# A change to a kernel

A Trainium2 kernel in Tile for eight cores. Each change is traced through the code before it is run; then its result is given, and at the end why.

## The inputs

From the reference program:

~~~python
D_MODEL = 1024
BATCH = 1
SEQ = 512
DEPTH = 2
GRID_W = 64
CTX_LEN = 256
HEAD_DIM = 64
N_HEADS_A = 8
N_KV_A = 2
N_HEADS_B = 8
N_HEADS_C = 8
N_KV_C = 2
MIX_WIDTH = HEAD_DIM * (N_HEADS_A + N_HEADS_B + N_HEADS_C)
Q_BLOCK = 128
NB_ROWS = 8
NB_COLS = 16
WINDOW = 128
ROPE_THETA = 10000.0
EPS = 1e-6
IN_SIZES = (
    N_HEADS_A * HEAD_DIM, N_KV_A * HEAD_DIM, N_KV_A * HEAD_DIM,
    N_HEADS_B * HEAD_DIM, N_HEADS_B * HEAD_DIM, N_HEADS_B * HEAD_DIM,
    N_HEADS_C * HEAD_DIM, N_KV_C * HEAD_DIM, N_KV_C * HEAD_DIM,
    MIX_WIDTH,
)
IN_WIDTH = sum(IN_SIZES)
kernel_name = "hybrid_parallel_groups_flow_backbone"
_drawn_inputs = setup_float32
def setup_float32(seed: int = 0) -> dict:
    key = jax.random.key(0)
    ks = jax.random.split(key, 14)
    f32 = jnp.float32
    n_rel = (2 * NB_ROWS - 1, 2 * NB_COLS - 1)
    return {
        "x": jax.random.normal(ks[0], (BATCH, SEQ, D_MODEL), f32),
        "c": jax.random.normal(ks[1], (BATCH, D_MODEL), f32),
        "ctx": jax.random.normal(ks[2], (BATCH, CTX_LEN, D_MODEL), f32),
        "c_ctx": jax.random.normal(ks[3], (D_MODEL,), f32),
        "norm_w": 1.0 + 0.05 * jax.random.normal(ks[4], (DEPTH, D_MODEL), f32),
        "ada_w": jax.random.normal(ks[5], (DEPTH, D_MODEL, 3 * D_MODEL), f32) * D_MODEL ** -0.5,
        "ada_b": 0.02 * jax.random.normal(ks[6], (DEPTH, 3 * D_MODEL), f32),
        "w_in": jax.random.normal(ks[7], (DEPTH, D_MODEL, IN_WIDTH), f32) * D_MODEL ** -0.5,
        "w_out": jax.random.normal(ks[8], (DEPTH, MIX_WIDTH, D_MODEL), f32) * MIX_WIDTH ** -0.5,
        "q_norm_a": 1.0 + 0.05 * jax.random.normal(ks[9], (DEPTH, HEAD_DIM), f32),
        "k_norm_a": 1.0 + 0.05 * jax.random.normal(ks[10], (DEPTH, HEAD_DIM), f32),
        "rpb_b": 0.1 * jax.random.normal(ks[11], (DEPTH, N_HEADS_B) + n_rel, f32),
        "sink_c": 0.5 * jax.random.normal(ks[12], (DEPTH, N_HEADS_C), f32),
        "final_norm_w": 1.0 + 0.05 * jax.random.normal(ks[13], (D_MODEL,), f32),
    }
def setup_float32(seed=0):
    import zlib
    import numpy as np
    out = dict(_drawn_inputs(seed))
    spreads = {}
    factors = {'norm_w': 2.723,
     'ada_b': 2.702,
     'q_norm_a': 8.0,
     'k_norm_a': 8.0,
     'rpb_b': 8.0,
     'sink_c': 64.0}
    for name, (base, spread) in spreads.items():
        noise = np.random.default_rng([zlib.crc32(name.encode()), seed]).standard_normal(out[name].shape)
        drawn = base * np.exp(spread * noise) if base else spread * noise
        out[name] = __import__('jax').numpy.asarray(drawn.astype(out[name].dtype))
    for name, factor in factors.items():
        out[name] = (out[name] * factor).astype(out[name].dtype)
    return out
def setup_inputs():
    return {k: jnp.asarray(v).astype(jnp.bfloat16) for k, v in setup_float32(0).items()}
~~~

## The kernel

This version passes the check below. Parts that the changes do not touch are left out, as marked.

~~~python
import numpy as np
from concourse import mybir
import concourse.bass as bass
A = mybir.AluOpType
F = mybir.ActivationFunctionType
X = mybir.AxisListType.X
bf = mybir.dt.bfloat16
f16 = mybir.dt.float16
f32 = mybir.dt.float32
CORES = ("core_a", "core_b", "hbm")
G8 = [list(range(8))]
NEG = -1.0e30
def input_shard_spec():
    return {
# ... lines 15 to 17 left out
        "ada_b": (None, CORES),
# ... lines 19 to 21 left out
def _consts():
# ... lines 23 to 27 left out
    win = np.full((64, 64), NEG, np.float32)
# ... lines 29 to 32 left out
    mt = np.tile(win.T, (2, 1))
# ... lines 34 to 39 left out
    S = np.concatenate([-sin, sin], 1).reshape(4, 128, 64).transpose(1, 0, 2)
# ... lines 41 to 45 left out
class Buf:
    def __init__(self, tag, bufs, make):
        self.tag, self.bufs, self.make, self.t = tag, bufs, make, None
    def __call__(self):
        if self.t is None:
            self.t = self.make()
        return self.t
def _buf(key):
    k = key[0] if isinstance(key, tuple) else key
    return k if isinstance(k, Buf) else None
class Plan:
    LAT = 200.0
# ... lines 58 to 67 stand in the diff
        deps = [set() for _ in range(n)]
        wr, rd = {}, {}
        for i, (eng, dur, fn, r, w, at) in enumerate(self.tasks):
            for k in r:
                deps[i] |= set(wr.get(k, ())[-1:])
                rd.setdefault(k, []).append(i)
            for k in w:
                deps[i] |= set(wr.get(k, ())[-1:]) | set(rd.get(k, ()))
                wr.setdefault(k, []).append(i)
                rd[k] = []
            deps[i].discard(i)
        succ = [[] for _ in range(n)]
        for i in range(n):
            for d in deps[i]:
                succ[d].append(i)
        def lat(a, b):
            ea, eb = self.tasks[a][0], self.tasks[b][0]
            return self.SAME[ea] if ea == eb else (0.0 if "X" in (ea, eb) else self.LAT)
        prio = [0.0] * n
        for i in reversed(range(n)):
            prio[i] = self.tasks[i][1] + max((lat(i, j) + prio[j] for j in succ[i]), default=0.0)
        users = {}
        bufs = [set() for _ in range(n)]
        for i, t in enumerate(self.tasks):
            for k in t[3] + t[4]:
                b = _buf(k)
                if b is not None:
                    bufs[i].add(b)
                    users.setdefault(b, []).append(i)
        for b in users:
            users[b] = sorted(set(users[b]))
# ... lines 99 to 107 stand in the diff
                    if len(q) >= b.bufs:
                        old = q[-b.bufs]
                        if any(u not in done for u in users[old]):
                            return None
                        t = max([t] + [done[u] + (self.LAT if self.tasks[u][0] != self.tasks[i][0] else 0.0) for u in users[old]])
            return t
        alloc = set()
# ... lines 115 to 121 stand in the diff
                    continue
                eng = self.tasks[i][0]
                st = e if eng == "X" else max(e, free.get(eng, 0.0))
                seen.append((st, i))
                key = (st, -prio[i], i)
                if best is None or key < best[0]:
                    best = (key, i, st)
            assert best is not None, "no task can start"
            _, i, st = best
            eng, dur = self.tasks[i][0:2]
            if eng != "X":
                st0, lim = st, st + min(0.6 * dur, 250.0)
                for st2, j in seen:
                    if self.tasks[j][0] == eng and st2 < lim and prio[j] - (st2 - st0) > prio[i] - (st - st0):
                        i, st = j, st2
            left.discard(i)
            start[i], done[i] = st, st + self.tasks[i][1]
            free[self.tasks[i][0]] = done[i]
            for b in bufs[i]:
# ... lines 141 to 157 stand in the diff
    nc = tc.nc
    eye, small_np, cs_np = _consts()
    d_eye = nc.inline_tensor(eye, name="c_eye")
    d_small = nc.inline_tensor(small_np.astype(mybir.dt.np(bf)), name="c_small")
    d_cs = nc.inline_tensor(cs_np, name="c_cs")
    pools = []
    def pool(**kw):
        p = tc.sbuf_pool(**kw)
        pools.append(p)
        return p.__enter__()
    cst = pool(name="cst", bufs=1)
    wrk = pool(name="wrk", bufs=2)
    pp = tc.psum_pool(name="ps", bufs=1)
    ps = pp.__enter__()
    def bank(tag, name, dt=f32, shape=None):
        return ps.tile(shape or [128, 512], dt, name=name, tag=tag, bufs=2)
    def one(name="one", dt=f32, shape=None):
        return bank("one", name, dt, shape)
    V, S, P, T, D = nc.vector, nc.scalar, nc.gpsimd, nc.tensor, nc.sync
    def after(inst, dep):
        tc.add_manual_dep(inst.ins, dep.ins.name, mybir.DependencyInfo(mybir.DependencyClass.Sync, mybir.DependencyReason.DATA), reason="order")
    dum = cst.tile([1, 2], f32, name="dum")
# ... lines 180 to 200 stand in the diff
    pid = D.partition_id()
    W = [cst.tile([128, 8, 768], bf, name=f"W{l}", tag=f"w{l}") for l in range(2)]
    kv = pid // 4
    def load_w(l, part):
        src = ins["w_in"][l].rearrange("(c p) n -> p c n", p=128)
        r64, g64 = pid * 64, kv * 64
        offs = [r64, r64 + 2304, r64 + 768, g64 + 512, g64 + 2816, r64 + 1280,
# ... lines 208 to 214 stand in the diff
    smallc = cst.tile([128, 512], bf, name="smallc")
    anti, mq, mtr = smallc[:, 0:128], smallc[:, 128:192], smallc[:, 192:256]
    tri = smallc[:, 256:512].rearrange("p (a b) -> p a b", a=2)
# ... lines 218 to 223 stand in the diff
    def loads_after_hx(dep):
        ds = [D.dma_start(out=smallc[:], in_=d_small[:])]
        ds += load_bias(0)
        ds += load_w(0, range(6, 12))
        ds.append(D.dma_start(out=snk[:], in_=ins["sink_c"][:, :].rearrange("l o -> o l").broadcast_to([128, 2])))
# ... lines 229 to 235 stand in the diff
            after(d, dep)
    HB = [[cst.tile([128, 14, 64], bf, name=f"HB{l}{q}", tag=("hb1" if q else f"hb0{l}")) for q in range(2)] for l in range(1)]
    BT = [cst.tile([128, 14, 64], bf, name=f"BT{l}") for l in range(2)]
    def load_bias(l):
        ds = []
        if l == 1:
            HB.append([cst.tile([128, 14, 64], bf, name=f"HB{l}{q}", tag=("hb1" if q else f"hb0{l}")) for q in range(2)])
        for q in range(2):
            for h in range(2):
                d0 = (1 - h) if q == 0 else h
                v = d_stg[l]
                src = bass.AP(v.tensor, v.offset + 31 * d0, [(1, 64), (31, 14), (1, 64)])
                ds.append(D.dma_start(out=HB[l][q][64 * h:64 * h + 64, :, :], in_=src))
        return ds
    def mask_q(l):
        P.tensor_tensor(HB[l][0][:], HB[l][0][:], mq.unsqueeze(1).broadcast_to([128, 14, 64]), A.add)
    def mask_t(l):
        P.tensor_tensor(BT[l][:], HB[l][1][:, ::-1, ::-1], mtr.unsqueeze(1).broadcast_to([128, 14, 64]), A.add)
    WO = [cst.tile([128, 3, 4, 1024], bf, name=f"WO{l}", tag=f"wo{l}") for l in range(2)]
    def load_wo(l):
        w = ins["w_out"][l]
        return [D.dma_start(out=WO[l][:, i], in_=w[512 * i:512 * i + 512, :].rearrange("(p d) n -> p d n", p=128)) for i in (1, 0, 2)]
    mhalf = cst.tile([128, 4], f32, name="mhalf")
    P.memset(mhalf[:], -0.5)
    onesb = cst.tile([128, 128], bf, name="onesb")
    P.memset(onesb[:], 1.0)
    epsc = cst.tile([128, 1], f32, name="epsc")
    P.memset(epsc[:], 1e-6)
# ... lines 264 to 270 stand in the diff
    idb = cst.tile([128, 128], bf, name="idb")
    idh = cst.tile([128, 128], f16, name="idh")
    nbT = cst.tile([128, 22], f32, name="nbT")
    modall = [cst.tile([128, 8, 3, 2], f32, name=f"modall{l}") for l in range(2)]
    sx = [cst.tile([128, 8, 2], f32, name=f"sx{l}") for l in range(2)]
    def mod_mm(l, pm):
        for j in range(3):
            for c in range(8):
                T.matmul(pm[:, 4 * j:4 * j + 4], lhsT=ada[l][:, c, 128 * j:128 * j + 128], rhs=ch[:, c, :], start=(c == 0), stop=(c == 7))
    def mod_sum(l, pm, m1, m2):
        pmv = pm[:, 0:12].rearrange("p (j e v) -> p j e v", j=3, e=2)
        V.tensor_tensor(m1[:], pmv[:, :, 0, :], nbT[:, 16 + 3 * l:19 + 3 * l].unsqueeze(2).broadcast_to([128, 3, 2]), A.add)
        return V.tensor_tensor(m2[:], pmv[:, :, 1, :], m1[:], A.add)
    def mod_scale(l):
        ma = modall[l][:].rearrange("p r j v -> p (r j) v")
        return V.scalar_tensor_tensor(sx[l][:], ma[:, 8:16, :], 1.0, nbT[:, 8 * l:8 * l + 8].unsqueeze(2).broadcast_to([128, 8, 2]), A.add, A.mult)
# ... lines 287 to 289 left out
    def rope_a(l):
        for q in range(2):
            P.tensor_tensor(CW[:, :, q, 0, :], cs[:, 0], wq32[:, l, q, :].unsqueeze(1).broadcast_to([128, 4, 64]), A.mult)
            for hf in range(2):
                a, b = 32 * hf, 32 - 32 * hf
                P.tensor_tensor(SW[:, :, q, 0, a:a + 32], cs[:, 1, :, a:a + 32], wq32[:, l, q, b:b + 32].unsqueeze(1).broadcast_to([128, 4, 32]), A.mult)
    XT = cst.tile([128, 8, 96], f32, name="XT")
    hTx = cst.tile([128, 8, 64], f16, name="hTx")
    hTc = cst.tile([128, 8, 32], f16, name="hTc")
# ... lines 299 to 307 left out
    RU = [cst.tile([128, 4, 96], f16, name=f"RU{h}") for h in range(3)]
# ... lines 309 to 319 left out
    def bc(ap, shape):
        return ap.broadcast_to(shape)
    def psum(tag, dt=f32, shape=None):
        return Buf(tag, 2, lambda: bank(tag, tag, dt, shape))
    def sbuf(tag, bufs, shape, dt):
        return Buf(tag, bufs, lambda: wrk.tile(shape, dt, name=tag, tag=tag, bufs=bufs))
    cx, xx = slice(64, 96), slice(0, 64)
    def h4(hf):
        return slice(4 * hf, 4 * hf + 4)
    def table(add, func, r, w):
        add("ACT", 1400, lambda: S.activation(dum[:, 0:1], dum[:, 1:2], func), r, w)
    def inv_rms(add, v, r):
        sl = (xx, cx)[v]
        n = sl.stop - sl.start
        pr = psum("one")
# ... lines 335 to 350 stand in the diff
        add("DVE", 85, lambda: V.scalar_tensor_tensor(cf[:], sg[:], 1.0, cc2[:], A.add, A.mult), ["sg", "cc2"], ["cf"])
        add("DVE", 77, lambda: V.tensor_scalar(cf2[:], cf[:], 0.5, 0.0, A.mult, A.add), ["cf"], ["cf2"])
        add("DVE", 77, lambda: V.tensor_copy(ch[:, :, 0:2].rearrange("p c v -> p v c"), cf2[:]), ["cf2"], ["ch0"])
        add("DVE", 85, lambda: V.tensor_tensor(ch[:, :, 2:4].rearrange("p c v -> p v c"), cf2[:], ch[:, :, 0:2].rearrange("p c v -> p v c"), A.subtract), ["ch0"], ["ch"])
        add("DVE", 135, lambda: V.tensor_copy(idb[:], idf[:]), ["idf"], ["idb"])
        pt = psum("one", bf, [128, 1024])
        add("PE", 20, lambda: T.transpose(pt()[:, 0:22], nb[0:22, :], idb[0:22, 0:22]), ["nb", "idb"], [pt])
        add("DVE", 88, lambda: V.tensor_copy(nbT[:], pt()[:, 0:22]), [pt], ["nbT"])
        pm = psum("one")
        m1, m2 = wrk.tile([128, 3, 2], f32, name="m1", bufs=1), cst.tile([128, 3, 2], f32, name="m2_0")
        add("PE", 620, lambda: mod_mm(0, pm()), ["ada", "ch"], [pm])
# ... lines 362 to 365 left out
        add("POOL", 60, send_mod, ["m2"], ["tm"])
        add("X", 3400, None, ["tm"], ["modall"])
        add("DVE", 85, lambda: mod_scale(0), ["modall"], ["sx"])
        px = [psum("st", bf, [128, 4, 96]) for _ in range(2)]
        for hf in range(2):
            def tr(hf=hf):
                for c in range(4):
                    T.transpose(px[hf]()[:, c, :], xl[:, 512 * hf + 128 * c:512 * hf + 128 * c + 128], idb[0:96, 0:96])
            add("PE", 330, tr, ["xl", "idb"], [px[hf]])
            add("ACT", 412, lambda hf=hf: S.activation(sqt[:, h4(hf), :], px[hf]()[:], F.Square, scale=1.0 / 32), [px[hf]], [("sq", hf)])
            add("DVE", 465, lambda hf=hf: V.tensor_copy(XT[:, h4(hf), :], px[hf]()[:]), [px[hf]], [("X", hf), (px[hf], "e")])
        for v in (1, 0):
            inv_rms(add, v, [("sq", 0), ("sq", 1)])
        ma = modall[0][:].rearrange("p r j v -> p (r j) v")
        tmp = sbuf("scr", 3, [128, 8, 96], f32)
        tmp2 = sbuf("scr", 3, [128, 8, 96], f32)
        xs = [("X", 0), ("X", 1)]
        add("DVE", 332, lambda: V.tensor_tensor(tmp()[:, :, cx], XT[:, :, cx], bc(rsb[:, cx].unsqueeze(1), [128, 8, 32]), A.mult), xs + [("rs", 1)], [(tmp, 1)])
        add("DVE", 602, lambda: V.tensor_tensor(tmp()[:, :, xx], XT[:, :, xx], bc(rsb[:, xx].unsqueeze(1), [128, 8, 64]), A.mult), xs + [("rs", 0)], [(tmp, 0)])
        add("DVE", 332, lambda: V.tensor_tensor(tmp2()[:, :, cx], tmp()[:, :, cx], bc(sx[0][:, :, 1:2], [128, 8, 32]), A.mult), [(tmp, 1), "sx"], [(tmp2, 1)])
        add("DVE", 335, lambda: V.tensor_tensor(hTc[:], tmp2()[:, :, cx], bc(ma[:, 0:8, 1:2], [128, 8, 32]), A.add), [(tmp2, 1)], ["hTc"])
        for c in range(8):
            if c < 4:
                add("ACT", 333, lambda c=c: S.activation(hTx[:, c, :], tmp()[:, c, xx], F.Identity, bias=ma[:, c, 0:1], scale=sx[0][:, c, 0:1]), [(tmp, 0), "sx"], [("hTx", c)])
            else:
                add("DVE", 223, lambda c=c: V.tensor_scalar(hTx[:, c, :], tmp()[:, c, xx], sx[0][:, c, 0:1], ma[:, c, 0:1], A.mult, A.add), [(tmp, 0), "sx"], [("hTx", c)])
        def send(i, dst, src):
            cc.remote_dma_broadcast_einops(dst[:], src[:], remote_sem=cc.sems[i], repeat="R p c t -> S p c R t")
            cc.wait_inc(cc.sems[i], 16, acquire=[dst[:]])
        hx = [("hTx", c) for c in range(8)]
        add("POOL", 60, lambda: send(1, HC, hTc), ["hTc"], ["HC"])
        add("POOL", 60, lambda: send(2, HX, hTx), hx + ["HC"], ["HX"])
        add("X", 4500, None, ["HC"], ["end"])
        add("X", 1500, None, ["HX"], ["end2"])
        table(add, F.Exp, [("sd", 0), ("sd", 1)] + hx[0:4], ["exp"])
        g = ["HX", "cs", "wqk"]
        add("POOL", 336, lambda: P.tensor_copy(wq32[:], wqk[:]), g, ["wq32"])
        add("POOL", 336, lambda: P.tensor_copy(CW[:, :, 0, 1, :], cs[:, 0]), g, ["CWc"])
        add("POOL", 336, lambda: P.tensor_copy(CW[:, :, 1, 1, :], CW[:, :, 0, 1, :]), g + ["CWc"], ["CWd"])
# ... lines 405 to 411 stand in the diff
        add = pl.add
        full = l == 0
        w = 96 if full else 64
        hx, vgw, late = (3200, 8500, 12000) if full else (3200, 0, 0)
        qk, sbs = {}, {}
        def project(t, p, a, cb=None):
            first = None
            for c in range(8):
                m = T.matmul(p()[:, 0:384], lhsT=ht(t, c), rhs=W[l][:, c, a:a + 384], start=(c == 0), stop=(c == 7))
                first = first or m
            if cb:
                cb(first)
# ... lines 424 to 439 left out
        def qk_post(j, nq):
# ... lines 441 to 447 left out
            add("ACT", 180 + 64 * nq, lambda: S.activation(sq()[:, :, q0:2, :], sb()[:, :, q0:2, 0, :], F.Square, scale=0.125), both, [sq])
            def red():
                V.tensor_reduce(ss()[:, :, q0:2], sq()[:, :, q0:2, :], axis=X, op=A.add)
                V.tensor_scalar(ss()[:, :, q0:2], ss()[:, :, q0:2], 1e-6, 0.0, A.add, A.add)
            add("DVE", 270 + 133 * nq, red, [sq], [ss])
            add("POOL", 300 + 330 * nq, lambda: P.tensor_tensor(rs()[:, :, q0:2], ss()[:, :, q0:2], mhalf[:, 0:2 * nq].rearrange("p (t q) -> p t q", t=2), A.pow), [ss], [rs])
            if t0 < 4:
                m2 = sbuf("rm2", 2, [128, 2, 2, 2, 64], f32)
                def swap():
                    for hf in range(2):
                        a, b = 32 * hf, 32 - 32 * hf
                        P.tensor_tensor(m2()[:].rearrange("p t q h d -> p (t q h) d")[:, :, a:a + 32],
                                        sb()[:].rearrange("p t q h d -> p (t q h) d")[:, :, b:b + 32],
                                        SW[:, t0:t0 + 2].rearrange("p t q h d -> p (t q h) d")[:, :, a:a + 32], A.mult)
                add("POOL", 1362, swap, both + ["SW"], [m2])
                add("DVE", 602, lambda: V.tensor_tensor(m1()[:].rearrange("p t q h d -> p (t q h d)"), sb()[:].rearrange("p t q h d -> p (t q h d)"),
                                                        CW[:, t0:t0 + 2].rearrange("p t q h d -> p (t q h d)"), A.mult), both + ["CW"], [m1])
                add("DVE", 335, lambda: V.tensor_tensor(m1()[:, :, :, 0, :], m1()[:, :, :, 0, :], m2()[:, :, :, 0, :], A.add), [m2], [m1])
                add("POOL", 680, lambda: P.tensor_tensor(q()[:, :, 1, :, :], m1()[:, :, :, 1, :], m2()[:, :, :, 1, :], A.add), [m1, m2], [(q, "C", 0), (q, "C", 1)])
            else:
                add("POOL", 350 * nq, lambda: P.tensor_tensor(m1()[:, :, q0:2, 0, :], sb()[:, :, q0:2, 0, :], bc(wq32[:, l, q0:2, :].unsqueeze(1), [128, 2, nq, 64]), A.mult), both, [m1])
            add("DVE", 70 + 133 * nq, lambda: V.tensor_tensor(q()[:, :, 0, q0:2, :], m1()[:, :, q0:2, 0, :], bc(rs()[:, :, q0:2].unsqueeze(3), [128, 2, nq, 64]), A.mult), [m1, rs], [(q, "A")])
        def qk_tr(j, nq, hs):
            t0, q = 2 * j, qk[j]
            n = len(hs)
            ptq = psum("one", f16, [128, n, 256])
            tk = slice(256 * j, 256 * j + 256)
            keys = [(q, "B", 0), (q, "B", 1)] if hs == (2,) else [(q, "A"), (q, "C", 0), (q, "C", 1)]
            def tr():
                for k, h in enumerate(hs):
# ... lines 478 to 488 left out
                    add("DVE", 198, lambda: V.tensor_scalar(QT[0:64, h0:h1, tk], ptq()[0:64, :, :], 0.125, 0.0, A.mult, A.add), [ptq], kq + [(ptq, "e")])
# ... lines 490 to 502 left out
            add("DVE", 270, lambda: V.scalar_tensor_tensor(gt[:, pos(t)[0], pos(t)[1], :], th()[:], 1.0, p()[:, 192:384], A.add, A.mult), [p, th], [("gt", t), (p, "e")])
# ... lines 504 to 507 left out
        def s_ctx(h, t):
            s = psum("s", f32, [128, 2, 256])
            def mm():
                for i in range(2):
                    T.matmul(s()[:, i, :], lhsT=QT[:, h, 128 * (t + i):128 * (t + i) + 128], rhs=KT[:, h, 512:768], start=True, stop=True)
            add("PE", 240, mm, [("QR", h), ("QT", h, t // 2), ("KT", h, 2)], [s])
            add("DVE", 598, lambda: V.tensor_reduce(mc[l][h][:, t:t + 2], s()[:], axis=X, op=A.max, negate=True), [s], [("mc", h, t)])
        def s_pass(h, t):
# ... lines 516 to 518 left out
            def mm():
                q = QT[:, h, 128 * t:128 * t + 128]
                T.matmul(s()[:, 0:n], lhsT=q, rhs=KT[:, h, 128 * lo:128 * hi], start=True, stop=(h == 0))
                if h == 1:
                    if t > 0:
                        T.matmul(s()[:, 0:128], lhsT=idb[:], rhs=tri[:, 0, :], start=False, stop=(t == 3))
                    if t < 3:
                        T.matmul(s()[:, n - 128:n], lhsT=idb[:], rhs=tri[:, 1, :], start=False, stop=True)
                if h == 2:
                    o = (6 - 2 * t) * 64
                    T.matmul(s()[:, 0:512], lhsT=anti, rhs=HB[l][0][:].rearrange("p d c -> p (d c)")[:, o:o + 512], start=False, stop=True)
            add("PE", (240, 260, 460)[h], mm, [("QR", h), ("QT", h, t // 2)] + all_k(h) + (["biasq"] if h == 2 else []), [s])
            add("DVE", 65 + 1.04 * n, lambda: V.tensor_reduce(mt[l][h][:, t:t + 1], s()[:, 0:n], axis=X, op=A.max, negate=True), [s], [("mt", h, t)])
        def rows(h, t0, n, key):
            pr = psum("one")
            def mm():
                for i in range(n):
                    T.matmul(pr()[0:65, 128 * i:128 * i + 128], lhsT=Mz[h][:, t0 + i, :], rhs=idh[:], start=True, stop=True)
# ... lines 537 to 541 left out
                add("DVE", 130, lambda: V.scalar_tensor_tensor(Mz[1][:, 0:4, 64], mt[l][1][:, 0:4], nsnk[:, l:l + 1], mc[l][1][:], A.min, A.min), r + ["snk"], [("Mz", h, 0)])
            else:
                add("DVE", 130, lambda: V.tensor_tensor(Mz[h][:, 0:4, 64], mt[l][h][:, 0:4], mc[l][h][:], A.min), r, [("Mz", h, 0)])
            rows(h, 0, 4, ("QR", h))
        def st_pass(h, k, PT):
# ... lines 547 to 550 left out
            def mm():
                T.matmul(s()[:, 0:n], lhsT=KT[:, h, 128 * k:128 * k + 128], rhs=QT[:, h, 128 * lo:128 * hi], start=True, stop=not masked)
                if masked and h == 2:
                    o = (6 - 2 * k) * 64
                    T.matmul(s()[:, 0:512], lhsT=idb[:], rhs=BTf[l][:, o:o + 512], start=False, stop=True)
                elif masked:
                    if k > 0:
                        T.matmul(s()[:, 0:128], lhsT=idb[:], rhs=tri[:, 0, :], start=False, stop=(k == 3))
                    if k < 3:
                        T.matmul(s()[:, n - 128:n], lhsT=idb[:], rhs=tri[:, 1, :], start=False, stop=True)
# ... lines 561 to 563 left out
        nb = nt // 2
        def normalise(h, y):
            rec = sbuf("rec", 3, [128, 2, 3], f32)
            yg = sbuf("yg", 2, [128, 2, 3, 64], f32)
            if h == 1:
# ... lines 569 to 571 left out
                if full:
                    add("ACT", 190, lambda: S.activation(es()[:, :, 2], Mz[1][:, 4:6, 64], F.Exp, bias=sinkf[:, l:l + 1]), [("Mz", 1, 4), "snk"], [(es, 1)])
                add("DVE", 75, lambda: V.scalar_tensor_tensor(dn()[:, :, 0:nb], es()[:, :, 0:nb], 2.0, y()[:, :, :, 64], A.mult, A.add), [y, (es, 0), (es, 1)], [dn])
                add("DVE", 100, lambda: V.reciprocal(rec()[:, :, 0:nb], dn()[:, :, 0:nb]), [dn], [rec])
            else:
                add("DVE", 100, lambda: V.reciprocal(rec()[:, :, 0:nb], y()[:, :, :, 64]), [y], [rec])
            add("DVE", 65 + 67 * nt, lambda: V.tensor_tensor(yg()[:, :, 0:nb, :], y()[:, :, :, 0:64], gt[:, :, 0:nb, 64 * h:64 * h + 64], A.mult), [y] + [("gt", t) for t in range(nt)], [yg])
            for a in range(2):
                add("DVE", 65 + 67 * nb, lambda a=a: V.tensor_tensor(U16[:, a, 0:nb, h, :], yg()[:, a, 0:nb, :], bc(rec()[:, a, 0:nb].unsqueeze(2), [128, nb, 64]), A.mult), [yg, rec], [("U", h, a)])
        def weigh(h, PT, y):
            def mm():
                for t in range(4):
                    ks = [k for k in range(6) if h != 1 or k > 3 or abs(k - t) <= 1]
                    for i, k in enumerate(ks):
                        T.matmul(y()[:, pos(t)[0], pos(t)[1], :], lhsT=PT()[:, k, 128 * t:128 * t + 128], rhs=V1[l][:, k, h, :], start=(i == 0), stop=(i == len(ks) - 1))
            add("PE", 560 if h == 1 else 800, mm, [(PT, k) for k in range(6)] + [("V", t) for t in range(6)], [y])
        def ctx_scores(h, PC):
            s = psum("s", f32, [128, 2, 256])
            def mm1():
                for t in range(2):
                    T.matmul(s()[:, t, :], lhsT=QT[:, h, 512 + 128 * t:640 + 128 * t], rhs=KT[:, h, 512:768], start=True, stop=True)
            def mx():
                if h == 1:
                    V.tensor_reduce(mt[0][1][:, 4:6], s()[:], axis=X, op=A.max, negate=True)
                    V.tensor_scalar(Mz[1][:, 4:6, 64], mt[0][1][:, 4:6], nsnk[:, 0:1], 0.0, A.min, A.add)
                else:
                    V.tensor_reduce(Mz[h][:, 4:6, 64], s()[:], axis=X, op=A.max, negate=True)
            add("PE", 240, mm1, [("QRc", h), ("QT", h, 2), ("KT", h, 2)], [s])
            add("DVE", 860 if h == 1 else 598, mx, [s] + (["snk"] if h == 1 else []), [("Mz", h, 4)])
            rows(h, 4, 2, ("QRc", h))
            s2 = psum("st", f32, [128, 2, 256])
            def mm2():
                for i in range(2):
                    T.matmul(s2()[:, i, :], lhsT=KT[:, h, 512 + 128 * i:640 + 128 * i], rhs=QT[:, h, 512:768], start=True, stop=True)
            add("PE", 240, mm2, [("QRc", h), ("QT", h, 2), ("KT", h, 2)], [s2])
            add("ACT", 478, lambda: S.activation(PC()[:], s2()[:], F.Exp), [s2], [PC])
        def ctx_weigh(h, PC, y):
            def mm3():
                for t in range(2):
                    for i in range(2):
                        T.matmul(y()[:, t, 2, :], lhsT=PC()[:, i, 128 * t:128 * t + 128], rhs=V1[0][:, 4 + i, h, :], start=(i == 0), stop=(i == 1))
            add("PE", 140, mm3, [PC, ("V", 4), ("V", 5)], [y])
        def send_u(h):
            for k in range(2):
                pu = psum("s", f16, [64, 4, 96])
                def tr(k=k, pu=pu):
                    for t in ((0, 1, 4) if full else (0, 1)):
                        o = pu()[:, 2 * t:2 * t + 2, 0:64] if t < 4 else pu()[:, :, 64:96]
                        T.transpose(o, U16[:, k, min(t, 2), h, :], idh[:])
                add("PE", 200 if full else 140, tr, [("U", h, k)], [pu])
# ... lines 622 to 624 left out
                    add("DVE", 65 + 2.1 * w, lambda pu=pu: V.tensor_copy(SU[h][:, 4:8, 0:w], pu()[:, :, 0:w]), [pu], [("SU", h, 1)])
            def send():
                cc.remote_dma_broadcast_einops(RU[h][:, :, 0:w], SU[h][:, :, 0:w], remote_sem=cc.sems[h], rearrange="R (a b) S f -> S (R a) b f", sizes={"a": 16, "b": 4})
                cc.wait_inc(cc.sems[h], 16, acquire=[RU[h][:]])
            add("POOL", 60, send, [("SU", h, 0), ("SU", h, 1)], [("TU", h)])
            add("X", 1300, None, [("TU", h)], [("RU", h)])
        po = [psum("pp", f32, [128, 4, 96] if full else None) for _ in range(2)]
        def out_mm(h, hf, start, stop):
            i = (0, 2, 1)[h]
            def mm():
                if full:
                    for c in range(4):
                        n = 512 * hf + 128 * c
                        for d in range(4):
                            T.matmul(po[hf]()[:, c, :], lhsT=WO[0][:, i, d, n:n + 128], rhs=RU[h][:, d, :], start=(start and c == 0 and d == 0), stop=(stop and c == 3 and d == 3))
# ... lines 640 to 646 stand in the diff
        add("X", 0, None, [], [("ht", t) for t in range(4)], at=hx)
        add("X", 0, None, [], ["wvg"], at=vgw)
        for t in (4, 5, 0, 1, 2, 3):
            p = psum("pp")
            nq = 2 if full or t < 4 else 1
            add("PE", 1500 if t > 3 else 1300, lambda t=t, p=p, nq=nq: project(t, p, 0 if nq == 2 else 192, on_first if t == 4 else None), [("ht", t)], [p])
            qk_evac(t, p, nq)
            if nq == 1:
                v_post(t, p, 192)
        for j in (2, 0, 1):
            qk_tr(j, 2 if full or j < 2 else 1, (2,))
        if full:
            add("X", 0, None, [], ["hb0"], at=6500)
            add("POOL", 1650, lambda: mask_q(0), ["hb0"], ["biasq"])
            add("POOL", 1650, lambda: mask_t(0), ["hb0"], ["biast"])
        for j in (2, 0, 1):
            qk_post(j, 2 if full or j < 2 else 1)
            qk_tr(j, 2 if full or j < 2 else 1, (0, 1))
        for t in ((4, 5, 0, 1, 2, 3) if full else (0, 1, 2, 3)):
            vg(t)
        if full:
            def sinks():
                V.tensor_scalar(nsnk[:], snk[:], -1.0, 0.0, A.mult, A.add)
                V.tensor_copy(sinkf[:], snk[:])
            add("X", 0, None, [], ["snk0"], at=late)
            add("DVE", 130, sinks, ["snk0"], ["snk"])
        heads = (2, 0, 1)
        for h in heads:
# ... lines 675 to 682 left out
            y = psum("one", f32, [128, 2, nb, 65])
            PC = sbuf("PC", 1, [128, 2, 256], f16)
            if full:
# ... lines 686 to 691 left out
        if full:
            pm = psum("one")
            m1, m2 = wrk.tile([128, 3, 2], f32, name="m1", bufs=1), cst.tile([128, 3, 2], f32, name="m2_1")
            add("X", 0, None, [], ["ada1"], at=16000)
            add("PE", 750, lambda: mod_mm(1, pm()), ["ada1"], [pm])
            add("DVE", 300, lambda: mod_sum(1, pm(), m1, m2), [pm], ["m2"])
            def send_mod():
                cc.remote_dma_broadcast_einops(modall[1][:], m2[:], remote_sem=cc.sems[3], repeat="R p j v -> S p R j v")
                cc.wait_inc(cc.sems[3], 16, acquire=[modall[1][:]])
# ... lines 701 to 707 stand in the diff
            def gate_row():
# ... lines 709 to 719 stand in the diff
                P.tensor_copy(gb()[:, :, xx], bc(ma[:, 16:24, 0:1], [128, 8, 64]))
                P.tensor_copy(gb()[:, :, cx], bc(ma[:, 16:24, 1:2], [128, 8, 32]))
            add("POOL", 890, gate_cols, [], [gb], at=16000)
        else:
# ... lines 724 to 729 stand in the diff
                        T.matmul(po[hf]()[0:64, 128 * c:128 * c + 128], lhsT=res[k][:, 4 * hf + c, :], rhs=idb[:], start=(c == 0 and k == 0), stop=False)
            for hf in range(2):
                add("PE", 450, lambda hf=hf: residual(hf), ["r0", "r1"] + [("V", t) for t in range(4)] + [("gt", t) for t in range(4)], [po[hf]])
        add("X", 0, None, [], ["wo"], at=20000 if full else 16000)
        for h in heads[0:2]:
            for hf in range(2):
                out_mm(h, hf, h == heads[0], False)
        for hf in range(2):
            out_mm(heads[2], hf, False, True)
        if full:
            table(add, F.Sqrt, last + [("SU", 1, 0)], ["sqrt"])
            ma = modall[1][:].rearrange("p r j v -> p (r j) v")
            tmp = sbuf("scr", 3, [128, 8, 96], f32)
            tmp2 = sbuf("scr", 3, [128, 8, 96], f32)
            for v, sl in ((1, cx), (0, xx)):
                wd = sl.stop - sl.start
                for hf in range(2):
                    add("DVE", 65 + 4.2 * wd, lambda hf=hf, sl=sl: V.tensor_tensor(tmp2()[:, h4(hf), sl], po[hf]()[:, :, sl], gb()[:, h4(hf), sl], A.mult), [po[hf], gb], [(tmp2, v, hf)])
                parts = [slice(0, 8)] if v else [h4(0), h4(1)]
                for k, c in enumerate(parts):
                    n = c.stop - c.start
                    src = [(tmp2, v, 0), (tmp2, v, 1)] if v else [(tmp2, v, k)]
                    add("DVE", 65 + 1.04 * n * wd, lambda c=c, sl=sl: V.tensor_tensor(XT[:, c, sl], tmp2()[:, c, sl], XT[:, c, sl], A.add), src, [("X", v, k)])
                    add("ACT", 95 + 0.83 * n * wd, lambda c=c, sl=sl: S.activation(sqt[:, c, sl], XT[:, c, sl], F.Square, scale=1.0 / 32), [("X", v, k)], [("sq", v, k)])
                inv_rms(add, v, [("sq", v, k) for k in range(len(parts))])
            add("DVE", 332, lambda: V.tensor_tensor(tmp()[:, :, cx], XT[:, :, cx], bc(sx[1][:, :, 1:2], [128, 8, 32]), A.mult), [("X", 1, 0), "sx1"], [(tmp, 1)])
            add("DVE", 332, lambda: V.tensor_tensor(tmp()[:, :, cx], tmp()[:, :, cx], bc(rsb[:, cx].unsqueeze(1), [128, 8, 32]), A.mult), [("rs", 1)], [(tmp, 1)])
            add("DVE", 335, lambda: V.tensor_tensor(hTc[:], tmp()[:, :, cx], bc(ma[:, 0:8, 1:2], [128, 8, 32]), A.add), [(tmp, 1)], ["hTc"])
# ... lines 758 to 770 stand in the diff
            ns = [slice(512 * hf, 512 * hf + 512) for hf in range(2)]
            fz = [sbuf("scr", 3, [64, 512], f32) for _ in range(2)]
            for hf in range(2):
                add("ACT", 615, lambda hf=hf: S.activation(sqt[0:64].rearrange("p c t -> p (c t)")[:, 0:512], po[hf]()[0:64, :], F.Square, scale=1.0 / 32, accum_out=ssx[:, hf:hf + 1]), [po[hf]], [("ss", hf), (po[hf], "s")])
                add("DVE", 602, lambda hf=hf: V.tensor_tensor(fz[hf]()[:], po[hf]()[0:64, :], fw[:, ns[hf]], A.mult), [po[hf], (po[hf], "s")], [fz[hf]])
            add("DVE", 130, lambda: V.tensor_scalar(ssx[:, 2:3], ssx[:, 0:1], ssx[:, 1:2], 1e-6, A.add, A.add), [("ss", 0), ("ss", 1)], ["ms"])
            add("POOL", 505, lambda: P.tensor_tensor(ssx[:, 3:4], ssx[:, 2:3], mhalf[0:64, 0:1], A.pow), ["ms"], ["rs"])
            add("ACT", 520, lambda: S.activation(fin[:, 0:512], fz[0]()[:], F.Copy, scale=ssx[:, 3:4]), [fz[0], "rs"], ["f0"])
            add("DVE", 396, lambda: V.tensor_scalar(fin[:, 512:1024], fz[1]()[:], ssx[:, 3:4], 0.0, A.mult, A.add), [fz[1], "rs"], ["f1"])
        return pl
    def exchange_h():
        with tc.collective(replica_groups=G8, shared_outs=[HX[:], HC[:]], sems=2) as cc:
            r1, r2 = cc.sems
            cc.remote_dma_broadcast_einops(HC[:], hTc[:], remote_sem=r1, repeat="R p c t -> S p c R t")
            cc.remote_dma_broadcast_einops(HX[:], hTx[:], remote_sem=r2, repeat="R p c t -> S p c R t")
            cc.wait_inc(r1, 16, acquire=[HC[:]])
            cc.wait_inc(r2, 16, acquire=[HX[:]])
    P.memset(KT[64:65, :, :], 1.0)
    for l in range(2):
        P.memset(V1[l][:, :, :, 64:65], 2.0)
    d_gate = nc.dram_tensor("d_gate", [1024], f32)
    gbc = cst.tile([128, 1024], f32, name="gbc")
    WOg = WO[1][:].bitcast(f16)
# ... lines 794 to 799 stand in the diff
        with tc.collective(replica_groups=G8, shared_outs=[modall[0][:], HC[:], HX[:]], sems=3) as cc:
            start_plan(cc).run()
        for l in range(2):
            with tc.collective(replica_groups=G8, shared_outs=[RU[h][:] for h in range(3)] + ([modall[1][:]] if l == 0 else []), sems=4 - l) as cc:
                layer_plan(l, cc, loads_layer1 if l else loads_after_hx).run()
            if l == 0:
# ... lines 806 to 808 left out
        for hf in range(2):
            cc.remote_dma_broadcast_einops(allf[hf][:], fin[:, 512 * hf:512 * hf + 512], remote_sem=cc.sems[hf], repeat="R p f -> S p R f")
        for hf in range(2):
            cc.wait_inc(cc.sems[hf], 16, acquire=[allf[hf][:]])
    for hf in range(2):
        n = slice(512 * hf, 512 * hf + 512)
        D.dma_start(out=outs[0][0].rearrange("(r t) n -> t r n", r=8)[:, :, n], in_=allf[hf][:])
    pp.__exit__(None, None, None)
    for p in reversed(pools):
        p.__exit__(None, None, None)
~~~

## The check

Each version is built for the chip and then run in the instruction-level simulator with its race detector on. The run must end, and the outputs must be finite and agree with the reference within bounds. A version can fail by a data race, a semaphore race, a deadlock, NaN or inf, wrong values, a read of memory that it has not written, or a refusal by the build. The simulator fills memory that was never written with NaN and refuses most reads of bytes that still belong to an earlier tile. Tile gives a tile its slot at its first write; tiles of one tag take their slots in the order in which the code first writes them, while other ready work may be reordered; a deadlock over slots is found when the kernel is built. The race detector takes semaphore waits and drains, with what follows from them, as order. Queue order serves between TensorE's matmuls and transposes, except in the row-tile case below; on another engine it does not order a compute instruction's write after an earlier compute instruction's read, whatever the distance. It also counts as data races, when nothing orders them, two engines on one PSUM bank and 32-partition quadrant, reads included; two matmuls from different row tiles of one tiling mode into one bank and quadrant; and two Pool instructions in which different Q7 cores both read or both write the same 16 partitions, the cores being counted from each operand's start partition. A wait on an engine's compute instruction covers its earlier compute instructions. Most reads of SBUF or PSUM bytes last written under another tensor's name are refused, padding included.

## Change 1, to the kernel above

~~~diff
--- before.py
+++ after.py
@@ -58,10 +58,11 @@
     SAME = {"PE": 0.0, "DVE": 130.0, "ACT": 190.0, "POOL": 100.0, "X": 0.0}
     def __init__(self):
         self.tasks = []
-        self.fills = set()
+        self.fills = {}
     def add(self, eng, dur, fn, r=(), w=(), at=0.0, fill=False):
         if fill:
-            self.fills.add(len(self.tasks))
+            self.fills[len(self.tasks)] = dur if eng == "ANY" else {eng: dur}
+            dur = 0.0
         self.tasks.append((eng, float(dur), fn, tuple(r), tuple(w), float(at)))
     def run(self):
         n = len(self.tasks)
@@ -99,9 +100,9 @@
         done, start = {}, {}
         free = {}
         order = {}
-        left = set(range(n)) - self.fills
+        left = set(range(n)) - set(self.fills)
         def earliest(i):
-            t = max([self.tasks[i][5]] + [done[d] + lat(d, i) for d in deps[i]])
+            t = max([self.tasks[i][5]] + [done[d] + lat(d, i) for d in deps[i] if d in done])
             for b in bufs[i]:
                 if b not in alloc:
                     q = order.get(b.tag, [])
@@ -115,7 +116,7 @@
         while left:
             best, seen = None, []
             for i in left:
-                if any(d not in done for d in deps[i]):
+                if any(d not in done and d not in self.fills for d in deps[i]):
                     continue
                 e = earliest(i)
                 if e is None:
@@ -141,17 +142,26 @@
                 if b not in alloc:
                     alloc.add(b)
                     order.setdefault(b.tag, []).append(b)
+        used = {}
         for i in sorted(self.fills):
-            eng, dur = self.tasks[i][0:2]
-            t = max([self.tasks[i][5]] + [done[d] + lat(d, i) for d in deps[i]])
-            for a, b in sorted((start[j], done[j]) for j in start if self.tasks[j][0] == eng):
-                if b > t:
-                    if a >= t + dur + 100.0:
-                        break
-                    t = b
-            start[i], done[i] = t, t + dur
+            best = None
+            for eng, dur in self.fills[i].items():
+                need = dur + 100.0 if eng == "POOL" else 0.55 * dur
+                t = max([self.tasks[i][5]] + [done[d] + self.LAT for d in deps[i]])
+                for a, b in sorted((start[j], done[j]) for j in start if used.get(j, self.tasks[j][0]) == eng):
+                    if b > t:
+                        if a >= t + need:
+                            break
+                        t = b
+                if best is None or t + dur < best[0]:
+                    best = (t + dur, t, eng)
+            done[i], start[i], used[i] = best
+            t = start[i]
+            assert all(start[j] > t for j in succ[i]), "a filler comes too late"
         for i in sorted(range(n), key=lambda i: (start[i], i)):
-            if self.tasks[i][2] is not None:
+            if self.tasks[i][0] == "ANY":
+                self.tasks[i][2](used[i])
+            elif self.tasks[i][2] is not None:
                 self.tasks[i][2]()
         return max(done.values())
 def kernel(tc, ins, outs):
@@ -180,21 +190,21 @@
     V.memset(dum[:], 1.0)
     cc2 = cst.tile([128, 2, 8], bf, name="cc2")
     S.dma_start(out=cc2[:, 0, :], in_=ins["c"][0].rearrange("(p c) -> p c", p=128))
-    S.dma_start(out=cc2[:, 1, :], in_=ins["c_ctx"][:].rearrange("(p c) -> p c", p=128))
+    D.dma_start(out=cc2[:, 1, :], in_=ins["c_ctx"][:].rearrange("(p c) -> p c", p=128))
     ada = [cst.tile([128, 8, 384], bf, name="ada0", tag="ada")]
     D.dma_start(out=ada[0][:], in_=ins["ada_w"][0].rearrange("(p c) n -> p c n", p=128))
     idf = cst.tile([128, 128], f32, name="idf")
     S.dma_start(out=idf[:], in_=d_eye[:])
+    S.activation(dum[:, 0:1], dum[:, 1:2], F.Tanh)
     nb = cst.tile([28, 128], bf, name="nb")
-    S.dma_start(out=nb[0:16, :], in_=ins["norm_w"][:, :].rearrange("l (c p) -> (l c) p", p=128))
-    S.dma_start(out=nb[16:22, :], in_=ins["ada_b"][:, :].rearrange("l (j p) -> (l j) p", p=128))
-    S.activation(dum[:, 0:1], dum[:, 1:2], F.Tanh)
+    D.dma_start(out=nb[0:16, :], in_=ins["norm_w"][:, :].rearrange("l (c p) -> (l c) p", p=128))
+    D.dma_start(out=nb[16:22, :], in_=ins["ada_b"][:, :].rearrange("l (j p) -> (l j) p", p=128))
     xl = cst.tile([96, 1024], bf, name="xl", tag="xl")
     D.dma_start(out=xl[0:64, :], in_=ins["x"][0])
     D.dma_start(out=xl[64:96, :], in_=ins["ctx"][0])
     wqk = cst.tile([128, 2, 2, 64], bf, name="wqk")
-    D.dma_start(out=wqk[:, :, 0, :], in_=ins["q_norm_a"][:, :].rearrange("(o l) d -> o l d", o=1).broadcast_to([128, 2, 64]))
-    D.dma_start(out=wqk[:, :, 1, :], in_=ins["k_norm_a"][:, :].rearrange("(o l) d -> o l d", o=1).broadcast_to([128, 2, 64]))
+    for i, k in enumerate(("q_norm_a", "k_norm_a")):
+        P.dma_start(out=wqk[:, :, i, :], in_=ins[k][:, :].rearrange("(o l) d -> o l d", o=1).broadcast_to([128, 2, 64]))
     cs = cst.tile([128, 2, 4, 64], f32, name="cs")
     stg = cst.tile([1, 2, 592], bf, name="stg")
     V.memset(stg[:], 0.0)
@@ -208,7 +218,6 @@
                 g64 + 640, g64 + 2944, r64 + 1792, r64 + 3072, r64 + 4096, r64 + 3584]
         return [D.dma_start(out=W[l][:, :, 64 * i:64 * i + 64], in_=src[:, :, bass.ds(offs[i], 64)]) for i in part]
     load_w(0, range(2))
-    D.dma_start(out=cs[:].rearrange("p a b c -> p (a b c)"), in_=d_cs[:])
     for l in range(2):
         D.dma_start(out=stg[0:1, l, 48:513], in_=ins["rpb_b"][l, 0].rearrange("(o d) j -> o (d j)", o=1))
     d_stg = nc.dram_tensor("d_stg", [2, 592], bf)
@@ -218,6 +227,7 @@
     snk = cst.tile([128, 2], bf, name="snk")
     def loads_after_mod(dep):
         ds = load_w(0, range(2, 6))
+        ds.append(D.dma_start(out=cs[:].rearrange("p a b c -> p (a b c)"), in_=d_cs[:]))
         ds.append(D.dma_start(out=d_stg[:, :].rearrange("(o l) j -> o l j", o=1), in_=stg[:]))
         for d in ds:
             after(d, dep)
@@ -229,7 +239,6 @@
         ada.append(cst.tile([128, 8, 384], bf, name="ada1", tag="ada"))
         ds.append(D.dma_start(out=ada[1][:], in_=ins["ada_w"][1].rearrange("(p c) n -> p c n", p=128)))
         ds += load_wo(0)
-        ds += load_wo(1)
         ds += load_bias(1)
         ds += load_w(1, range(12))
         for d in ds:
@@ -264,7 +273,6 @@
     KT = cst.tile([128, 3, 768], f16, name="KT")
     QT = cst.tile([128, 3, 768], f16, name="QT")
     V.memset(KT[64:128], 0.0)
-    V.memset(QT[64:128], 0.0)
     Mz = [cst.tile([128, 6, 65], f16, name=f"Mz{h}") for h in range(3)]
     V1 = [cst.tile([128, 6, 3, 65], f16, name=f"V1{l}") for l in range(2)]
     ch = cst.tile([128, 8, 4], f16, name="ch")
@@ -335,16 +343,22 @@
         def mm():
             for c in range(8):
                 T.matmul(pr()[:, 0:n], lhsT=onesb[:], rhs=sqt[:, c, sl], start=(c == 0), stop=(c == 7))
-        add("PE", 300, mm, r, [pr])
+        add("PE", 300, mm, r, [pr, ("pr", v)])
         add("ACT", 145 + 0.83 * n, lambda: S.activation(sd[:, sl], pr()[:, 0:n], F.Sqrt, bias=epsc[:]), [pr, "sqrt"], [("sd", v)])
         add("DVE", 65 + 6.3 * n, lambda: V.reciprocal(rsb[:, sl], sd[:, sl]), [("sd", v)], [("rs", v)])
+    def warm(add, n, r, src):
+        pw = psum("pp")
+        def mm():
+            for _ in range(n):
+                T.matmul(pw()[:], lhsT=onesb[:], rhs=src, start=True, stop=True)
+        add("PE", 430 * n, mm, r, [pw])
     def start_plan(cc):
         pl = Plan()
         add = pl.add
         sg = cst.tile([128, 2, 8], f32, name="sg")
         cf = cst.tile([128, 2, 8], f32, name="cf")
         cf2 = cst.tile([128, 2, 8], f32, name="cf2")
-        for k, t in (("cc2", 2600), ("idf", 3000), ("ada", 4500), ("nb", 3500), ("xl", 5300), ("wqk", 5600), ("cs", 9700)):
+        for k, t in (("cc2", 2300), ("idf", 5000), ("ada", 4900), ("nb", 5000), ("xl", 5400), ("wqk", 6600), ("cs", 11000)):
             add("X", 0, None, [], [k], at=t)
         add("ACT", 110, lambda: S.activation(sg[:], cc2[:], F.Tanh, scale=0.5), ["cc2"], ["sg"])
         table(add, F.Sqrt, ["sg"], ["sqrt"])
@@ -405,7 +419,9 @@
         add("POOL", 680, lambda: [P.tensor_copy(SW[:, :, q, 1, :], cs[:, 1]) for q in range(2)], g, ["SWc"])
         add("POOL", 3000, lambda: rope_a(0), ["wq32"] + g, ["CWa"])
         add("POOL", 1000, lambda: [P.memset(m[:], 0.0) for m in Mz], g, ["Mz"])
-        add("DVE", 135, lambda: V.tensor_copy(idh[:], idf[:]), ["idf", "hTc"], ["idh"])
+        add("DVE", 135, lambda: V.tensor_copy(idh[:], idf[:]), ["idf"] + hx, ["idh"])
+        add("DVE", 1207, lambda: V.memset(QT[64:128], 0.0), hx, ["qz"])
+        warm(add, 10, [("pr", 0)], ada[0][:, 0:2, 0:256])
         return pl
     def layer_plan(l, cc, on_first):
         pl = Plan()
@@ -640,7 +656,7 @@
                 else:
                     for d in range(4):
                         T.matmul(po[hf]()[0:64, :], lhsT=RU[h][:, d, 0:64], rhs=WOg[:, i, d, 512 * hf:512 * hf + 512], start=False, stop=(stop and d == 3))
-            add("PE", 700 if full else 880, mm, [("RU", h), "wo"], [po[hf]])
+            add("PE", 700 if full else 880, mm, [("RU", h), "wo"] + ([] if full else [("wg", i, hf, d) for d in range(4)]), [po[hf]])
         if not full:
             add("POOL", 1400, lambda: P.memset(QT[64:65, :, 0:512], 0.0), [], [("QR", h) for h in range(3)])
         add("X", 0, None, [], [("ht", 4), ("ht", 5)])
@@ -701,7 +717,7 @@
             add("POOL", 60, send_mod, ["m2"], ["tm"])
             add("X", 1700, None, ["tm"], ["modall1"])
             add("DVE", 85, lambda: mod_scale(1), ["modall1"], ["sx1"])
-            add("X", 0, None, [], ["hb1"], at=45000)
+            add("X", 0, None, [], ["hb1"], at=28000)
             add("POOL", 1650, lambda: mask_q(1), ["hb1"], ["biasq1"], fill=True)
             add("POOL", 1650, lambda: mask_t(1), ["hb1"], ["biast1"], fill=True)
             add("POOL", 3000, lambda: rope_a(1), [], ["CW", "SW"], at=20000)
@@ -709,11 +725,6 @@
                 D.dma_start(out=d_gate[:].rearrange("(c p) -> p c", p=128), in_=modall[1][:].rearrange("p r j v -> p (r j) v")[:, 16:24, 0])
                 D.dma_start(out=gbc[:], in_=d_gate[:].rearrange("(o n) -> o n", o=1).broadcast_to([128, 1024]))
             add("X", 5000, gate_row, ["modall1"], ["gbc"])
-            for j, i in enumerate((1, 0, 2)):
-                for hf in range(2):
-                    for d in range(4):
-                        n = slice(512 * hf, 512 * hf + 512)
-                        add("POOL", 1150, lambda i=i, d=d, n=n: P.tensor_tensor(WOg[:, i, d, n], WO[1][:, i, d, n], gbc[:, n], A.mult), ["gbc"], [], at=31000 + 6000 * j, fill=True)
             gb = sbuf("scr", 3, [128, 8, 96], f32)
             def gate_cols():
                 ma = modall[0][:].rearrange("p r j v -> p (r j) v")
@@ -724,6 +735,11 @@
             res = [cst.tile([128, 8, 64], bf, name=f"res{i}") for i in range(2)]
             add("POOL", 520, lambda: P.tensor_copy(res[0][:], XT[:, :, xx]), [], ["r0"], at=17000)
             add("POOL", 1000, lambda: P.tensor_tensor(res[1][:], XT[:, :, xx], res[0][:], A.subtract), ["r0"], ["r1"])
+            for j, i in enumerate((1, 0, 2)):
+                for hf in range(2):
+                    for d in range(4):
+                        n = slice(512 * hf, 512 * hf + 512)
+                        add("ANY", {"POOL": 1150.0, "DVE": 600.0}, lambda e, i=i, d=d, n=n: (P if e == "POOL" else V).tensor_tensor(WOg[:, i, d, n], WO[1][:, i, d, n], gbc[:, n], A.mult), [], [("wg", i, hf, d)], at=9000 + 4000 * j, fill=True)
             def residual(hf):
                 for c in range(4):
                     for k in range(2):
@@ -758,13 +774,16 @@
             add("X", 6500, None, ["hTc"], ["end"])
             for hf in range(2):
                 add("DVE", 331, lambda hf=hf: V.tensor_tensor(tmp()[:, h4(hf), xx], XT[:, h4(hf), xx], bc(rsb[:, xx].unsqueeze(1), [128, 4, 64]), A.mult), [("rs", 0), ("X", 0, hf)], [(tmp, 0, hf)])
-            for c in (0, 4, 1, 5, 2, 6, 3, 7):
+            for c in (0, 4, 3, 7, 1, 5, 2, 6):
                 r = [(tmp, 0, c // 4), "sx1"]
-                if c < 4:
+                if c in (3, 7):
+                    add("POOL", 300, lambda c=c: P.tensor_scalar(hTx[:, c, :], tmp()[:, c, xx], sx[1][:, c, 0:1], ma[:, c, 0:1], A.mult, A.add), r, [("hTx", c)])
+                elif c < 4:
                     add("ACT", 333, lambda c=c: S.activation(hTx[:, c, :], tmp()[:, c, xx], F.Identity, bias=ma[:, c, 0:1], scale=sx[1][:, c, 0:1]), r, [("hTx", c)])
                 else:
                     add("DVE", 223, lambda c=c: V.tensor_scalar(hTx[:, c, :], tmp()[:, c, xx], sx[1][:, c, 0:1], ma[:, c, 0:1], A.mult, A.add), r, [("hTx", c)])
             hx_ = [("hTx", c) for c in range(8)]
+            warm(add, 7, [("pr", 0), "hTc"], ada[0][:, 0:2, 0:256])
             add("X", 3000, None, hx_, ["end2"])
             table(add, F.Exp, [("sd", 0), ("sd", 1)] + hx_, ["exp"])
         else:
@@ -794,6 +813,8 @@
     fin = cst.tile([64, 1024], bf, name="fin")
     fw = cst.tile([64, 1024], bf, name="fw", tag="xl")
     def loads_layer1(first):
+        for d in load_wo(1):
+            after(d, first)
         after(D.dma_start(out=fw[:], in_=ins["final_norm_w"][:].rearrange("(o n) -> o n", o=1).broadcast_to([64, 1024])), first)
     E = mybir.EngineType
     with tc.manual_schedule(engines={E.PE, E.Activation, E.DVE, E.Pool}):
~~~

### Trace

1. The diff, hunk by hunk.
 - Plan: `fills` becomes a dict that gives each filler task a dict of engine to duration. A filler may be "ANY", and `earliest` skips filler dependencies.
 - Start loads: `cc2`, `nb` and `wqk` DMAs change queue. The `cs` load moves into `loads_after_mod`.
 - `loads_after_hx` loses `load_wo(1)`; `loads_layer1` gains it.
 - The early `V.memset(QT[64:128], 0.0)` goes; a DVE task in `start_plan` replaces it.
 - `inv_rms` also writes key `("pr", v)`. New `warm` uses a "pp" bank, `onesb` and a caller's `src`.
 - `start_plan`: new load times, later `idh`, and `warm(add, 10, ...)` on `ada[0]`.
 - `out_mm` in layer 1 reads keys `("wg", i, hf, d)`. The 24 gate products move from layer 0 to layer 1, on Pool or DVE.
 - The `hb1` time falls to 28000. Columns 3 and 7 of `hTx` go to Pool in layer 0, with `warm(add, 7, ...)` on `ada[0]`.

2. Planner. Can a filler be placed before its producer? Fillers run after the main loop and use `done[d] + self.LAT`, so their own inputs are all timed. Within one plan, consumers of a filler appear only in `out_mm`, and `assert all(start[j] > t for j in succ[i])` guards them. Whether that assert holds depends on times that left-out lines influence, so it cannot be evaluated here. For an "ANY" task `lat` compares "ANY" with "PE" and returns LAT, so the missing key in `SAME` is never looked up. Mechanically the planner closes.

3. Moved start loads. `cc2[:, 1, :]`, `nb` and `wqk` are still written whole by DMAs that precede their readers in the code, and none casts or transposes. `cs` is now issued in `loads_after_mod`. Its readers are `CW`, `SW` and `rope_a`, all emitted with key "cs" and "HX" in their lists, at 11000 or later, whereas the mod call belongs to the earlier `send_mod` region, partly in left-out lines. No printed line puts a reader before it.

4. QT memset. Is row 64 read before it is zero? The task reads `hx` and is emitted in `start_plan`, before any layer 0 task. Layer 0 first writes the columns of `QT[0:64, ...]` and only then has matmuls over all 128 partitions of them; row 64 is written after the first of these. Tile tracks these overlaps, so the memset comes first. Closed. `idh`, moved after `hx`, still precedes layer 0's transposes.

5. Gate products in layer 1. `load_wo(1)` runs in `loads_layer1`, called through `on_first` at t == 4 of layer 1. Code order decides whether the products follow that call; the planned time is 9000, 13000 and 17000, while the first projection follows `hx` at 3200, so the load comes first in emission. `WOg = WO[1][:].bitcast(f16)` is the same tensor, so no new name appears. Pool and DVE both reach SBUF. For w = 64, `out_mm` waits on four `("wg", i, hf, d)` keys for d 0 to 3, exactly the rows it reads. Closed.

6. Pool `tensor_scalar` on `hTx[:, c, :]` for c in (3, 7): input `tmp` fp32 in SBUF, scalars `sx[1][:, c, 0:1]` and `ma[:, c, 0:1]` both fp32 in SBUF. There is no PSUM operand, so GPSIMD's lack of a PSUM port is not touched. Legal.

7. First `warm`. `src = ada[0][:, 0:2, 0:256]` is [128, 2, 256] bf16, 512 moving columns; `onesb` is [128,128] bf16; output is one 2 KiB bank of fp32. The Trainium skill's limit of one bank per matmul is met. `ada[0]` was loaded at the start and read by `mod_mm(0, ...)`. In `start_plan`, `ada[1]` does not exist yet, so the tile is still live. All ten matmuls use `start=True` and nobody reads the result. This one closes.

8. Second `warm`, in layer 0's `if full` tail: `warm(add, 7, [("pr", 0), "hTc"], ada[0][:, 0:2, 0:256])`. Which tile holds the bytes then? `ada[0]` is `cst.tile([128, 8, 384], bf, name="ada0", tag="ada")`, and `cst` is `pool(name="cst", bufs=1)`. The second tile is `ada.append(cst.tile([128, 8, 384], bf, name="ada1", tag="ada"))`, also tag "ada". There is one slot for two tiles.

9. When is `ada1` first written? The line `D.dma_start(out=ada[1][:], ...)` stands in the load function whose `ds` is closed by `after(d, dep)`, together with `load_wo(0)`, `load_bias(1)` and `load_w(1, range(12))`. Layer 0 gets it as `loads_after_hx` and calls it through `cb(first)` in `project` for t == 4, the first projection. So the write of `ada1` is traced near the start of layer 0.

10. What does that write wait for? With one slot it needs `ada0` released, and a release depends on every accessor of `ada0`. Before the diff the last printed accessor was `mod_mm(0)` in the start plan, so the slot came free. Now the seven warm matmuls of step 8 are accessors too, at layer 0's tail.

11. Can those matmuls run without `ada1`? Their task reads "hTc". `hTc` comes from `tmp`, whose DVE task reads "sx1", from `mod_scale(1)`, from "modall1", from `send_mod`, from `m2`, from `mod_sum(1)`, from `mod_mm(1, pm())`. That reads `lhsT=ada[l][:, c, ...]` with l = 1. So the planner places `mod_mm(1)` (at 16000) before the warm matmuls, and PE is in `tc.manual_schedule(engines={E.PE, ...})`, which keeps that order.

12. The circle: the `ada1` DMA waits for `ada0`'s release; the release waits for the warm matmuls; those follow `mod_mm(1)` on PE; `mod_mm(1)` waits for the `ada1` DMA. Could a second slot break it? `bufs=1` and no `bufs` on either tile call, so none. Could the stale read be served instead from `ada1`'s bytes? The name is still `ada[0]`; list index 0 remains the old tile after `append`. If the slot were somehow handed over anyway, the read would be of another tile's data, a second way to fail.

13. The "pp" bank of that warm: `po[0]` and `po[1]` fill both slots, and the planner lets `pw` in only once the users of `po[0]` are done. That part closes.

14. Weighing: the slot cycle over tag "ada" depends on no timing, since the planner's keys and the fixed PE order put `mod_mm(1)` before the late warm. The planner's assert in step 2 is only an open possibility. The forecast is a deadlock over slots, found at build, with a refused stale read as the lesser alternative.

Verdict before the run: it deadlocks (chance of passing: 4 in 100).

### Result

The version deadlocked.

~~~text
concourse.bass_interp.DeadlockException: Deadlock detected!
Tile ada1_366 (needed by I-367, InstDMACopy from kernel.py::240) is waiting for a slot of tag 'ada' of pool 'cst' (bufs=1); all of that tag's slots are held by ada0_108.
If the tiles on a line above must be live at the same time, raise bufs= for their tag or give some of them another tag.
Core 0, ins I-841, InstMatmult from kernel.py::287 deadlocked waiting for instruction I-367, InstDMACopy from kernel.py::240 to complete in instruction I-841
Core 0, ins I-842, InstMatmult from kernel.py::287 deadlocked waiting for instruction I-367, InstDMACopy from kernel.py::240 to complete in instruction I-842
Core 0, ins I-842, InstMatmult from kernel.py::287 deadlocked waiting for instruction I-841, InstMatmult from kernel.py::287 to start in instruction I-842
Core 0, ins I-843, InstMatmult from kernel.py::287 deadlocked waiting for instruction I-842, InstMatmult from kernel.py::287 to start in instruction I-843
Core 0, ins I-846, InstMatmult from kernel.py::287 deadlocked waiting for instruction I-367, InstDMACopy from concourse/ker
~~~

## Trying a fix

Steps 8 to 12 found it. I-367 at line 240 is the `ada[1]` load, waiting on `ada0_108` in the single 'ada' slot; I-841 at line 287 is `mod_mm(1)`. The late `warm` holds the slot. It needs another finished source; `smallc`, 512 columns wide, shares no printed tag.

~~~diff
--- before.py
+++ after.py
@@ -784,5 +784,5 @@
                     add("DVE", 223, lambda c=c: V.tensor_scalar(hTx[:, c, :], tmp()[:, c, xx], sx[1][:, c, 0:1], ma[:, c, 0:1], A.mult, A.add), r, [("hTx", c)])
             hx_ = [("hTx", c) for c in range(8)]
-            warm(add, 7, [("pr", 0), "hTc"], ada[0][:, 0:2, 0:256])
+            warm(add, 7, [("pr", 0), "hTc"], smallc[:])
             add("X", 3000, None, hx_, ["end2"])
             table(add, F.Exp, [("sd", 0), ("sd", 1)] + hx_, ["exp"])
~~~

With `smallc` as source, the last use of `ada0` is in the start plan, so the `ada1` load gets its slot. `smallc` is bf16 [128, 512], written whole by one DMA early in layer 0, and its masks sum to finite fp32 values in a bank nobody reads. No space or slot is added. The remaining risk is a fault hidden behind the deadlock, such as in the moved loads or the gate products on two engines. Chance of passing: 84 in 100.

The patched version passed the check.

The run confirms that, with `smallc[:]` as source, the slot deadlock is gone and no second fault shows; the patched version was not run on a chip. The patch cures the fault and gives up nothing: both warm-ups stay. That the `smallc` sums are finite rests partly on left-out lines of `_consts`, though nobody reads them. A second slot for tag "ada" would also break the circle, at 6144 more bytes per partition, if SBUF has the room; that was not run. No run tested the other hunks alone.

## Why change 1 failed

A tag with one slot gives it to the next tile only when every accessor of the tile before is done. The rule applies here because of `bufs=1` and the shared tag in the code. Before the change no printed instruction after the start plan touched `ada[0]`, so the later load found the slot released in time. The circle depended on no timing, and the late matmuls needed no value from that tile.

On a chip. The build stops while the instructions are being ordered, so no program exists and nothing reaches a chip.

The trace in hindsight. Step 12 decided it, from the accessors gathered in steps 8 to 11. Step 5 is false at "the first projection follows `hx` at 3200": that time gates only `("ht", t)` for t 0 to 3, while the first projection, t == 4, reads `("ht", 4)`, which has no start time; the load still comes first. Step 3 is loosely worded at "Its readers are `CW`, `SW` and `rope_a`": `cs` is the source, and the `tensor_copy` and `rope_a` instructions read it to write `CW` and `SW`. Step 3 is false at "all emitted with key "cs" and "HX" in their lists": `rope_a(1)` in layer 0 reads `cs` too, and its task has an empty read list and the time 20000; it still comes after the start plan, whose own tasks read `cs`. Step 3 is false at "written whole" for `nb`: the two DMAs shown write rows 0 to 21 of its 28, which are the rows that the printed transpose reads. Steps 2 and 3 rested partly on left-out lines. The patched version keeps the planner unchanged, so its run settles step 2's open assert there.

To carry over. When a change adds a late access, read or write, to a tile whose slot a later tile of the same tag must take, check whether that access is ordered, by data or by a fixed engine order, after work that needs the later tile.
